# Hand-over from the pool layer to the out-projection: last-unit vector work, first loads, and the order of the sample products

A Trainium2 kernel in raw Bass, reviewed for correctness before it was run.

## The reference

~~~python
import math
import jax, jax.numpy as jnp
from jax import lax
import numpy as np
D_MODEL = 1024
BATCH = 1
SEQ = 2048
DEPTH = 2
DEC_BATCH = 8
DEC_SEQ = 4
PAST_LEN = 1024
PAGE_SIZE = 128
N_A_LAYERS = DEPTH // 2
N_B_LAYERS = DEPTH - N_A_LAYERS
D_A = 2 * D_MODEL
POOL_WINDOWS = (2, 4, 8, 16)
N_POOL_GROUPS = len(POOL_WINDOWS)
G_A = D_A // N_POOL_GROUPS
POOL_BUF = max(POOL_WINDOWS) - 1
N_HEADS = 8
HEAD_DIM = D_MODEL // N_HEADS // 2
KD = 2 * HEAD_DIM
VD = 2 * HEAD_DIM
D_B = N_HEADS * VD
Q_BLOCK = 128
SCALE = HEAD_DIM ** -0.5
EPS = 1e-6
kernel_name = 'yoco_pool_diffattn_decode_step'
def rmsnorm(x, g):
    xf = x.astype(jnp.float32)
    y = xf * lax.rsqrt(jnp.mean(xf * xf, axis=-1, keepdims=True) + EPS)
    return (y * g.astype(jnp.float32)).astype(x.dtype)
def alibi_slopes():
    return jnp.asarray(2.0 ** (-8.0 * np.arange(1, N_HEADS + 1) / N_HEADS), dtype=jnp.float32)
def multiscale_pool(u_ext, pos0):
    b, l, _ = u_ext.shape
    t = l - POOL_BUF
    c = jnp.concatenate([jnp.zeros((b, 1, D_A), jnp.float32), jnp.cumsum(u_ext, axis=1)], axis=1)
    pos = pos0 + jnp.arange(t, dtype=jnp.float32)
    outs = []
    for g, w in enumerate(POOL_WINDOWS):
        sl = slice(g * G_A, (g + 1) * G_A)
        hi = c[:, POOL_BUF + 1:POOL_BUF + 1 + t, sl]
        lo = c[:, POOL_BUF + 1 - w:POOL_BUF + 1 - w + t, sl]
        cnt = jnp.minimum(jnp.float32(w), pos + 1.0)
        outs.append((hi - lo) / cnt[None, :, None])
    pooled = jnp.concatenate(outs, axis=-1)
    return pooled - u_ext[:, POOL_BUF:]
def pool_layer(x, buf, pos0, g_norm, w_in, w_map, scale, w_out):
    b, t, _ = x.shape
    uz = rmsnorm(x, g_norm) @ w_in
    u, z = uz[..., :D_A], uz[..., D_A:]
    u_ext = jnp.concatenate([buf.astype(u.dtype), u], axis=1)
    mix = multiscale_pool(u_ext.astype(jnp.float32), pos0)
    mix = jnp.einsum('btgi,gio->btgo', mix.reshape(b, t, N_POOL_GROUPS, G_A), w_map.astype(jnp.float32))
    mix = (mix.reshape(b, t, D_A) * scale.astype(jnp.float32)).astype(x.dtype)
    y = (mix * jax.nn.silu(z)) @ w_out
    return x + y, u_ext[:, -POOL_BUF:]
def shared_kv(x, g_norm, w_kv):
    b, t, _ = x.shape
    kv = rmsnorm(x, g_norm) @ w_kv
    k = kv[..., :N_HEADS * KD].reshape(b, t, N_HEADS, 2, HEAD_DIM)
    v = kv[..., N_HEADS * KD:].reshape(b, t, N_HEADS, VD)
    return k, v
def diff_attn_prompt(q, k, v, lam):
    b, s = q.shape[:2]
    nblk = s // Q_BLOCK
    slopes = alibi_slopes()
    kf = k.astype(jnp.float32)
    vf = v.astype(jnp.float32)
    kpos = jnp.arange(s, dtype=jnp.float32)
    qb = jnp.moveaxis(q.reshape(b, nblk, Q_BLOCK, N_HEADS, 2, HEAD_DIM), 1, 0)
    starts = jnp.arange(nblk, dtype=jnp.float32) * Q_BLOCK
    def block(args):
        qi, start = args
        sc = jnp.einsum('bqhcd,bkhcd->bhcqk', qi.astype(jnp.float32), kf) * SCALE
        dist = (start + jnp.arange(Q_BLOCK, dtype=jnp.float32))[:, None] - kpos[None, :]
        sc = sc - slopes[:, None, None, None] * dist
        sc = jnp.where(dist >= 0, sc, -jnp.inf)
        p = jax.nn.softmax(sc, axis=-1)
        a = p[:, :, 0] - lam * p[:, :, 1]
        return jnp.einsum('bhqk,bkhv->bqhv', a, vf)
    o = lax.map(block, (qb, starts))
    return jnp.moveaxis(o, 0, 1).reshape(b, s, N_HEADS, VD)
def diff_attn_sample(q, k, v, k_past, v_past, lam):
    p_len = k_past.shape[1]
    t = q.shape[1]
    slopes = alibi_slopes()
    qf = q.astype(jnp.float32)
    s_past = jnp.einsum('bqhcd,bkhcd->bhcqk', qf, k_past.astype(jnp.float32)) * SCALE
    s_new = jnp.einsum('bqhcd,bkhcd->bhcqk', qf, k.astype(jnp.float32)) * SCALE
    tpos = jnp.arange(t, dtype=jnp.float32)
    dist_past = (p_len + tpos)[:, None] - jnp.arange(p_len, dtype=jnp.float32)[None, :]
    dist_new = tpos[:, None] - tpos[None, :]
    s_past = s_past - slopes[:, None, None, None] * dist_past
    s_new = jnp.where(dist_new >= 0, s_new - slopes[:, None, None, None] * dist_new, -jnp.inf)
    p = jax.nn.softmax(jnp.concatenate([s_past, s_new], axis=-1), axis=-1)
    a = p[:, :, 0] - lam * p[:, :, 1]
    return (jnp.einsum('bhqk,bkhv->bqhv', a[..., :p_len], v_past.astype(jnp.float32))
            + jnp.einsum('bhqk,bkhv->bqhv', a[..., p_len:], v.astype(jnp.float32)))
def diff_layer(x, k, v, attend, layer_idx, g_norm, w_in, lq1, lk1, lq2, lk2, subln_g, w_out):
    b, t, _ = x.shape
    lambda_init = 0.8 - 0.6 * math.exp(-0.3 * layer_idx)
    qz = rmsnorm(x, g_norm) @ w_in
    q = qz[..., :D_B].reshape(b, t, N_HEADS, 2, HEAD_DIM)
    z = qz[..., D_B:]
    lam = (jnp.exp(jnp.sum(lq1.astype(jnp.float32) * lk1.astype(jnp.float32)))
           - jnp.exp(jnp.sum(lq2.astype(jnp.float32) * lk2.astype(jnp.float32))) + lambda_init)
    o = attend(q, k, v, lam)
    o = rmsnorm(o, subln_g) * (1.0 - lambda_init)
    y = (o.reshape(b, t, D_B).astype(x.dtype) * jax.nn.silu(z)) @ w_out
    return x + y
def trunk(x, pool_bufs, pos0, attend, norm_a_g, w_in_a, w_map_a, scale_a, w_out_a,
          norm_kv_g, w_kv, norm_b_g, w_in_b, lambda_q1, lambda_k1, lambda_q2, lambda_k2,
          subln_g, w_out_b, norm_f_g):
    new_bufs = []
    k = v = None
    for l in range(DEPTH):
        if l < N_A_LAYERS:
            x, buf = pool_layer(x, pool_bufs[l], pos0, norm_a_g[l], w_in_a[l], w_map_a[l],
                                scale_a[l], w_out_a[l])
            new_bufs.append(buf)
            if l == N_A_LAYERS - 1:
                k, v = shared_kv(x, norm_kv_g, w_kv)
        else:
            j = l - N_A_LAYERS
            x = diff_layer(x, k, v, attend, l, norm_b_g[j], w_in_b[j], lambda_q1[j], lambda_k1[j],
                           lambda_q2[j], lambda_k2[j], subln_g[j], w_out_b[j])
    return rmsnorm(x, norm_f_g), k, v, jnp.stack(new_bufs)
def setup_inputs(seed: int = 0) -> dict:
    key = jax.random.key(seed)
    ks = jax.random.split(key, 32)
    n_pages = PAST_LEN // PAGE_SIZE
    n_used = DEC_BATCH * n_pages
    n_pool = (n_used * 5) // 4
    nrm = jax.random.normal
    f32 = jnp.float32
    page_table = jax.random.permutation(ks[0], n_pool)[:n_used].astype(jnp.int32).reshape(DEC_BATCH, n_pages)
    return {
        'x_prompt': nrm(ks[1], (BATCH, SEQ, D_MODEL), f32),
        'x_sample': nrm(ks[2], (DEC_BATCH, DEC_SEQ, D_MODEL), f32),
        'cache_k': nrm(ks[3], (n_pool, PAGE_SIZE, N_HEADS, KD), f32),
        'cache_v': nrm(ks[4], (n_pool, PAGE_SIZE, N_HEADS, VD), f32),
        'state_pool': nrm(ks[5], (N_A_LAYERS, DEC_BATCH, POOL_BUF, D_A), f32),
        'page_table': page_table,
        'norm_a_g': 1.0 + 0.02 * nrm(ks[6], (N_A_LAYERS, D_MODEL), f32),
        'w_in_a': nrm(ks[7], (N_A_LAYERS, D_MODEL, 2 * D_A), f32) * D_MODEL ** -0.5,
        'w_map_a': nrm(ks[8], (N_A_LAYERS, N_POOL_GROUPS, G_A, G_A), f32) * G_A ** -0.5,
        'scale_a': 1.0 + 0.02 * nrm(ks[9], (N_A_LAYERS, D_A), f32),
        'w_out_a': nrm(ks[10], (N_A_LAYERS, D_A, D_MODEL), f32) * D_A ** -0.5,
        'norm_kv_g': 1.0 + 0.02 * nrm(ks[11], (D_MODEL,), f32),
        'w_kv': nrm(ks[12], (D_MODEL, N_HEADS * (KD + VD)), f32) * D_MODEL ** -0.5,
        'norm_b_g': 1.0 + 0.02 * nrm(ks[13], (N_B_LAYERS, D_MODEL), f32),
        'w_in_b': nrm(ks[14], (N_B_LAYERS, D_MODEL, 2 * D_B), f32) * D_MODEL ** -0.5,
        'lambda_q1': 0.1 * nrm(ks[15], (N_B_LAYERS, HEAD_DIM), f32),
        'lambda_k1': 0.1 * nrm(ks[16], (N_B_LAYERS, HEAD_DIM), f32),
        'lambda_q2': 0.1 * nrm(ks[17], (N_B_LAYERS, HEAD_DIM), f32),
        'lambda_k2': 0.1 * nrm(ks[18], (N_B_LAYERS, HEAD_DIM), f32),
        'subln_g': 1.0 + 0.02 * nrm(ks[19], (N_B_LAYERS, VD), f32),
        'w_out_b': nrm(ks[20], (N_B_LAYERS, D_B, D_MODEL), f32) * D_B ** -0.5,
        'norm_f_g': 1.0 + 0.02 * nrm(ks[21], (D_MODEL,), f32),
    }
def reference(x_prompt, x_sample, cache_k, cache_v, state_pool, page_table,
              norm_a_g, w_in_a, w_map_a, scale_a, w_out_a, norm_kv_g, w_kv,
              norm_b_g, w_in_b, lambda_q1, lambda_k1, lambda_q2, lambda_k2,
              subln_g, w_out_b, norm_f_g):
    b_p, s_p, _ = x_prompt.shape
    zero_bufs = jnp.zeros((N_A_LAYERS, b_p, POOL_BUF, D_A), x_prompt.dtype)
    y_prompt, k_p, v_p, pool_prompt = trunk(
        x_prompt, zero_bufs, 0.0, diff_attn_prompt,
        norm_a_g, w_in_a, w_map_a, scale_a, w_out_a, norm_kv_g, w_kv,
        norm_b_g, w_in_b, lambda_q1, lambda_k1, lambda_q2, lambda_k2, subln_g, w_out_b, norm_f_g)
    db, t_s, _ = x_sample.shape
    n_pages = page_table.shape[1]
    past_len = n_pages * PAGE_SIZE
    k_past = cache_k[page_table].reshape(db, past_len, N_HEADS, 2, HEAD_DIM)
    v_past = cache_v[page_table].reshape(db, past_len, N_HEADS, VD)
    attend_s = lambda q, k, v, lam: diff_attn_sample(q, k, v, k_past, v_past, lam)
    y_sample, k_s, v_s, pool_sample = trunk(
        x_sample, state_pool, float(past_len), attend_s,
        norm_a_g, w_in_a, w_map_a, scale_a, w_out_a, norm_kv_g, w_kv,
        norm_b_g, w_in_b, lambda_q1, lambda_k1, lambda_q2, lambda_k2, subln_g, w_out_b, norm_f_g)
    k_prompt_pages = k_p.reshape(b_p, s_p // PAGE_SIZE, PAGE_SIZE, N_HEADS, KD)
    v_prompt_pages = v_p.reshape(b_p, s_p // PAGE_SIZE, PAGE_SIZE, N_HEADS, VD)
    k_sample_rows = k_s.reshape(db, t_s, N_HEADS, KD)
    v_sample_rows = v_s
    return (y_prompt, y_sample, k_prompt_pages, v_prompt_pages, k_sample_rows, v_sample_rows, pool_prompt, pool_sample)
_drawn_inputs = setup_inputs
def setup_inputs(seed=0):
    import zlib
    import numpy as np
    out = dict(_drawn_inputs(seed))
    spreads = {}
    factors = {'norm_a_g': 2.753,
     'scale_a': 5.222,
     'norm_kv_g': 2.834,
     'norm_b_g': 5.712,
     'lambda_q1': 2.794,
     'lambda_k1': 3.835,
     'lambda_q2': 2.983,
     'lambda_k2': 6.024,
     'subln_g': 8.0,
     'norm_f_g': 2.721}
    for name, (base, spread) in spreads.items():
        noise = np.random.default_rng([zlib.crc32(name.encode()), seed]).standard_normal(out[name].shape)
        drawn = base * np.exp(spread * noise) if base else spread * noise
        out[name] = __import__('jax').numpy.asarray(drawn.astype(out[name].dtype))
    for name, factor in factors.items():
        out[name] = (out[name] * factor).astype(out[name].dtype)
    return out
~~~

## The kernel before

This version passed the check below.

Parts that the change does not touch are left out, as marked.

~~~python
import math
from contextlib import ExitStack
import numpy as np
import concourse.bass as bass
from concourse import mybir
ALU = mybir.AluOpType
ACT = mybir.ActivationFunctionType
F32 = mybir.dt.float32
F32R = mybir.dt.float32r
I32 = mybir.dt.int32
AX_X = mybir.AxisListType.X
ds = bass.ds
P = 128
EPS = 1e-6
class Chain:
    def __init__(self, engine, sem, base, steps=None):
        self.engine, self.sem, self.base, self.n, self.steps = engine, sem, base, 0, steps
    def done(self, instruction):
        self.n += 1
        instruction.then_inc(self.sem, 1)
    def wait(self):
        self.engine.wait_ge(self.sem, self.base + self.n)
# ... lines 23 to 27 left out
class Memory:
    def __init__(self, nc, ctx, part):
        self.nc, self.ctx, self.part, self.sems, self.held = nc, ctx, part, [], ExitStack()
    def sb(self, name, shape, dt=F32):
        return self.ctx.enter_context(self.nc.sbuf_tensor(f"{self.part}_{name}", shape, dt))
    def ps(self, name, shape, dt=F32):
        return self.ctx.enter_context(self.nc.psum_tensor(f"{self.part}_{name}", shape, dt))
    def sem(self, name):
        s = self.held.enter_context(self.nc.semaphore(f"{self.part}_{name}"))
# ... lines 37 to 99 left out
WINDOWS = (2, 4, 8, 16)
DOUBLINGS = (1, 2, 4, 8)
HIST = max(WINDOWS) - 1
FIRST = max(WINDOWS)
WROW = len(DOUBLINGS) + 1 + FIRST
LAYER_B = 1
LAMBDA_INIT = 0.8 - 0.6 * math.exp(-0.3 * LAYER_B)
class Norm:
    def __init__(self, m, blocks, ident, place, slots, junk, small, banks, gain, width, first_in=None, joined=None, ready=0, early=()):
        self.ready, self.early = ready, early
        self.joined, self.joined_in = joined, m.sem("norm_joined_in") if joined else None
# ... lines 111 to 137 left out
    def square(self, act, b):
# ... lines 139 to 141 left out
        n = self.blocks[b][1]
        ring = len(self.slots)
        act.wait_ge(self.x_in[b % ring], 16 * (b // ring) + 16)
        act.wait_ge(self.cleared, 1)
# ... lines 146 to 217 left out
FREE = 1
# ... lines 219 to 222 left out
GROUPS = (1, 2, 3, 0)
NORM_FIRST = {0: 0, **{b: 2 * b for b in range(1, 9)}}
MAP_AT = {1: 0, 2: 1, 3: 2, 6: 3}
A11, A12, A22, S1, S2, S3, S4, A21 = range(8)
X_OF = (A11, S2, A12, S1, S3, A22, S4)
class PoolNorm(Norm):
    def __init__(self, m, blocks, ident, small, slots, rows_main, banks, junk, junk_main, gain, joined):
        super().__init__(m, blocks, ident, None, slots, junk, small, banks, None, slots[0].shape[1], joined=joined)
        self.front, self.rows_main, self.junk_main, self.columns, self.columns_in = 9, rows_main, junk_main, gain, m.sem("norm_gain")
    def slot(self, b):
        return self.slots[b % len(self.slots)] if b < self.front else self.rows_main
    def read_before(self, b):
        return b - len(self.slots) + 1 if b < self.front else b
    def junk_of(self, b):
        return self.junk if b < self.front else self.junk_main
class PoolLayer:
    def __init__(self, nc, ctx, D, K, place, x_sample):
# ... lines 240 to 242 left out
        NG = D["w_map_a"].shape[1]
        DA = D["w_in_a"].shape[2] // 2
        self.DA, self.NG, self.GA = DA, NG, DA // NG
        self.GC = GC = self.GA // P
        KH, TH = KC // 2, 512
        self.KH, self.TH, self.T = KH, TH, 2 * TH
        NB, R, S = D["state_pool"].shape[1], x_sample.shape[0], D["x_prompt"].shape[1]
        self.R, self.SP = R, S // self.T
        EW, SW = HIST + self.T, GC * NB * (HIST + R // NB)
# ... lines 252 to 290 left out
        HD = D["lambda_q1"].shape[1]
# ... lines 292 to 319 left out
    def run(self, nxt):
        nc, D, K = self.nc, self.D, self.K
        m, norm = self.m, self.norm
        KC, KH, TH, T, R, DA, NG, GA, GC = self.KC, self.KH, self.TH, self.T, self.R, self.DA, self.NG, self.GA, self.GC
        NB = D["state_pool"].shape[1]
        TS = R // NB
        EW, STEP = HIST + T, HIST + TS
        SW = GC * NB * STEP
        NW = 3
        VN = 4 * NG
        NU = self.SP * VN
        NM = 7 * NU
        NI = NG * KC
        FIRST_K = 2
        LAM_AT, X_AT, FOLD_AT, LAST = 12, 26, VN + 2, NU - 1
        self.NM, self.NU, self.VN, self.LAST = NM, NU, VN, LAST
        raw_in, map_in, w_in, raw, wsum = self.raw_in, self.map_in, self.w_in, self.raw, self.wsum
        wmap, map_hi, map_lo, wt_hi, wt_lo, wcopy = self.wmap, self.map_hi, self.map_lo, self.wt_hi, self.wt_lo, self.wcopy
# ... lines 338 to 353 left out
        (hi, lo, mm, by_act, by_dve, silu, gated, pooled, seq, old_out, w_summed, x_summed, x_hi, x_lo, zs_made, z_copied,
         z_turned, z_taken, z_gated, halves_made, lead_made) = (m.sem(n) for n in (
             "hi", "lo", "mm", "by_act", "by_dve", "silu", "gated", "pooled", "seq", "old_out", "w_summed", "x_summed", "x_hi",
             "x_lo", "zs_made", "z_copied", "z_turned", "z_taken", "z_gated", "halves_made", "lead_made"))
        self.mm, self.lo, self.by_act, self.by_dve, self.pooled, self.gated, self.z_gated = (
            mm, lo, by_act, by_dve, pooled, gated, z_gated)
        self.out_sem, self.fold_out = out_sem, fold_out
        ident_made, windows_made, state_in, lam_in, dotted, exped, differed, columns_in = (
# ... lines 362 to 371 left out
        CI = len(columns)
        place = lambda t: t[:, :].rearrange("p (i n) -> p i n", i=8)
        fold_place = [place(t) for t in ring]
        def at(n):
            sp, v = divmod(n, VN)
            return sp, GROUPS[v // 4], v % 4 // 2, "uz"[v % 2], n // 2
        def block_of(n, a):
            _, g, h, _, _ = at(n)
            return GC * g + 2 * h + a
        def segments(t):
            return t[:, 0:SW].rearrange("p (s t) -> p s t", t=STEP)
        def quadrant(n, i):
            if i in (1, 5):
                return wsum[:, 1, :, :]
            if i in (3, 4):
                return wsum[:, {3: 0, 4: 2}[i], :, :]
            k, c = {0: (0, 0), 2: (1, 0), 6: (1, 1)}[i]
            return raw[n % 2][:, k * KH:(k + 1) * KH, c * P:(c + 1) * P]
        def out_of(n, q):
            t, a = q // 10 - 1, q % 10 - 1
            if at(n)[3] == "u":
                return ext[a][:, HIST + t * TH:HIST + (t + 1) * TH]
            return z[a][:, t * TH:(t + 1) * TH]
        def pool_length(n):
            sp, g, _, _, _ = at(n)
            return g + 2 + (2 if sp == 0 else 0)
        def pool_steps(n, i):
            slots = (0, 1, 2, 3, 5, 6) if n == LAST - 1 else (0, 1, 2, 3, 5, 6, 7, 8)
            count = 2 * pool_length(n)
            return [k for k in range(count) if slots[k * len(slots) // count] == i]
        def pair_at(unit):
            p, r = divmod(unit - 1, 3)
            return (4 + p, r) if unit >= 1 and p < 4 else (None, None)
        def norm_block_at(n):
            p, r = pair_at(n)
            return 2 * p + 1 + r if p is not None and r < 2 else None
        def map_step(x):
            for g in range(NG):
                at = g * KC + (KC - 1 if g + 1 < NG else KC - 2)
                if x - at in (0, 1):
                    return g, x - at
            return None, None
        def first_norm_steps(x):
            return [(b, x - s) for b, s in NORM_FIRST.items() if 0 <= x - s <= 4]
        def stage_of(p):
            return self.stage[p % 2 if p < 4 else 2]
        def stage_free(eng, p):
            if p in (2, 3):
                eng.wait_ge(x_out[p % 2], 16)
# ... lines 421 to 424 left out
        def row_operand_at(q):
            if q < 7:
                return {0: 3, 1: 4, 3: 5, 4: 6}.get(q)
            return {106: 7, 108: 8, 110: 9, 112: 10, 114: 11, 115: 12, 117: 13}.get(q - 7 * (VN - 16))
        def fold_item(n):
            return n - FOLD_AT if 0 <= n - FOLD_AT < nxt.EARLY else None
        def on_sp(sp):
# ... lines 432 to 434 left out
            def load_w(n):
# ... lines 436 to 440 left out
                sp.dma_start(raw[n % 2][:, :, :], src).then_inc(w_in[n % 2], 16)
            def load_x(y):
                p, i = divmod(y, 7)
                if y >= 2:
# ... lines 445 to 483 left out
            for x in range(NI):
# ... lines 485 to 513 left out
                if x == 24:
                    sp.wait_ge(w_turned, (NG - 1) * KC)
                    sp.wait_ge(u_made, NG - 1)
                    for s in x_out:
                        sp.wait_ge(s, 32)
                    load_x(0)
                    load_x(1)
                if x in (27, 28, 30):
                    load_x({27: 2, 28: 3, 30: 4}[x])
                if x == 29:
                    sp.wait_ge(state_turned, NG)
                    load_w(1)
            for n in range(NU):
                s, g, h, kind, k = at(n)
                if n == 0:
                    load_x(5)
                    load_x(6)
                if n == VN - 2:
                    for out in x_out:
                        sp.wait_ge(out, 64)
                    load_x(7)
                    load_x(8)
                b = norm_block_at(n)
                if b is not None:
# ... lines 538 to 551 left out
                if r == 0:
                    store_x(p)
                if n == VN - 1:
                    for y in (9, 10, 11):
                        load_x(y)
                if n + 2 < NU:
                    sp.wait_ge(lo, 7 * n + 7)
                    if s == 0 and kind == "z":
                        sp.wait_ge(zs_made, k + 1)
                    load_w(n + 2)
                if n == VN - 1:
                    for y in (12, 13):
                        load_x(y)
            nxt.first_loads(sp)
            store(LAST, 0)
            store(LAST, 1)
            sp.wait_ge(old_out, 16)
            sp.wait_ge(u_out, 16 * 2 * GC * NG)
# ... lines 570 to 631 left out
        def on_act(act):
# ... lines 633 to 709 left out
            def x_high(y):
                p, i = divmod(y, 7)
                act.wait_ge(x_in[y % 2], 16 * (y // 2) + 16)
                if p:
                    act.wait_ge(mm, 7 * (VN * p - 1) + i + 1)
                elif i == 0:
                    act.wait_ge(multiplied, (NG - 1) * KC)
# ... lines 717 to 754 left out
            def sample_silu(k):
                act.wait_ge(z_turned, k + 1)
                if k:
                    act.wait_ge(z_gated, k)
                act.activation(zsil[:, :], zt_bank, ACT.Silu).then_inc(z_taken, 1)
            turned_high(0)
# ... lines 761 to 780 left out
            for n in range(NU):
                s, g, h, kind, k = at(n)
                for i in range(7):
# ... lines 784 to 809 left out
                    if x is not None and i == 4:
                        act.wait_ge(columns_in, 16 * CI)
                        act.wait_ge(fold_in[x % 2], 32 * (x // 2) + 32)
                        nxt.scale_parts(act, x, fold_place[x % 2])
                    if n == LAST and i == 5:
                        nxt.first_high(act)
            gate_part(LAST, 21)
            gate_part(LAST, 12)
        def on_dve(dve):
            c = Chain(dve, seq, 0)
# ... lines 820 to 967 left out
            def gate_sample(n):
# ... lines 969 to 971 left out
                for a in range(2):
                    fb = block_of(n, a)
                    x = dve.scalar_tensor_tensor(out=K["mixed"][:, fb, :], in0=K["mixed"][:, fb, :], scalar=K["scale"][:, fb:fb + 1],
                                                 in1=zsil[:, a * R:(a + 1) * R], op0=ALU.mult, op1=ALU.mult)
                x.then_inc(z_gated, 1)
            norm.clear(dve)
            turned_low(0)
# ... lines 979 to 1005 left out
            for n in range(NU):
                s, g, h, kind, k = at(n)
                for i in range(7):
                    q = 7 * n + i
                    if q:
                        results(q - 1)
                    w_low(q + 2)
                    y = row_operand_at(q)
                    if y is not None:
                        x_low(y)
                    if kind == "z":
                        for step in pool_steps(n - 1, i):
                            pool_op(n - 1, step)
                    elif n:
                        for step in pool_steps(n - 2, 7 + i):
                            pool_op(n - 2, step)
                        if i in (2, 3):
                            gate(n - 1, i - 2)
                        if i == 4 and n <= VN:
                            gate_sample(n - 1)
                    b = norm_block_at(n - 1)
                    if b is not None and i == 1:
                        norm_step(b, 1)
                    b = norm_block_at(n)
                    if b is not None and i == 6:
                        norm_step(b, 0)
                    if n == LAST and i == 6:
                        nxt.first_low(dve)
            results(NM - 1)
            gate(LAST, 0)
            gate(LAST, 1)
        def on_pe(pe):
            def turn_w(x):
                if x >= NI:
                    return
                g, k = divmod(x, KC)
                pe.wait_ge(raw_in[NG if g == 0 and k < FIRST_K else g], 16)
                if x >= 2:
                    pe.wait_ge(wt_lo_made, x - 1)
                for j in range(GC):
                    t = pe.transpose(wt_bank[x % 2][:, j * P:(j + 1) * P], self.raw_of(g)[:, k, j * P:(j + 1) * P],
                                     K["ident"][:, :])
                t.then_inc(w_turned, 1)
            def multiply(x):
                g, k = divmod(x, KC)
                pe.wait_ge(wt_lo_made, x + 1)
                if x >= 2:
                    pe.wait_ge(w_copied, x - 1)
                for j in range(GC):
# ... lines 1055 to 1114 left out
            def product(n, i):
                q = 7 * n + i
                pe.wait_ge(lo, q + 1)
                if n % VN == 0:
                    pe.wait_ge(x_lo, 7 * (n // VN) + i + 1)
                wait_bank(n, i)
                begun = i in (2, 4, 6)
# ... lines 1122 to 1127 left out
                x.then_inc(mm, 1)
            def sample_product(n):
                k = n // 2
                if k:
# ... lines 1132 to 1161 left out
            for n in range(NU):
                s, g, h, kind, k = at(n)
                for i in range(7):
                    product(n, i)
                    if s == 0 and kind == "z" and i == 2:
                        sample_product(n)
                    if s == 0 and kind == "z" and i == 4:
                        sample_turn(k)
# ... lines 1170 to 1173 left out
class OutLayer:
    def __init__(self, nc, ctx, D, full, rest, rows_x, early):
        self.nc, self.ctx, self.D, self.full, self.rest, self.rows_x = nc, ctx, D, full, rest, rows_x
        w = D["w_out_a"][0]
        self.KC, self.N = w.shape[0] // P, w.shape[1]
# ... lines 1179 to 1188 left out
    def pair(self, i):
        return (i + self.KC // self.LK // 2) % (self.KC // self.LK)
    def chunks(self, i):
        return range(self.pair(i) * self.LK, (self.pair(i) + 1) * self.LK)
    def load_w(self, sp, i):
        wv = self.D["w_out_a"][0].rearrange("(k p) n -> p k n", p=P)
        sp.dma_start(self.wst[i % 2][:, :, :], wv[:, self.pair(i) * self.LK:(self.pair(i) + 1) * self.LK, :]).then_inc(self.w_sem[i % 2], 16)
    def first_loads(self, sp):
        before = self.before
        for out in before.out_sem:
            sp.wait_ge(out, 16 * before.VN // 2)
        sp.wait_ge(before.mm, 7 * before.LAST + 1)
        self.load_w(sp, 0)
        sp.wait_ge(before.mm, 7 * before.LAST + 2)
        self.load_g(sp, 0, 0, P)
        self.load_g(sp, 1, 1, P)
        for out in before.fold_out:
            sp.wait_ge(out, 16 * self.EARLY // 2)
        self.load_w(sp, 1)
    def first_high(self, act):
        k0, k1 = self.chunks(0)
        act.wait_ge(self.w_sem[0], 16)
        for r, k in enumerate((k0, k1)):
            act.wait_ge(self.before.mm, 7 * self.before.LAST + 3)
            act.activation(self.wh[:, k, :], self.wst[0][:, r, :], ACT.Copy).then_inc(self.w_hi, 1)
        act.wait_ge(self.g_sem[0], 16)
        act.wait_ge(self.before.mm, 7 * self.before.LAST + 4)
        act.activation(self.gh[0][:, k0:, :], self.gst[0][:, k0:, :], ACT.Copy).then_inc(self.g_begun_hi, 1)
    def first_low(self, dve):
        k0, k1 = self.chunks(0)
        for r, k in enumerate((k0, k1)):
            dve.wait_ge(self.w_hi, r + 1)
            dve.tensor_tensor(self.wl[:, k, :], self.wst[0][:, r, :], f32(self.wh[:, k, :]), ALU.subtract).then_inc(self.w_lo, 1)
        dve.wait_ge(self.g_begun_hi, 1)
        dve.tensor_tensor(self.gl[0][:, k0:, :], self.gst[0][:, k0:, :], f32(self.gh[0][:, k0:, :]), ALU.subtract
                          ).then_inc(self.g_begun, 1)
    def run(self, nxt, before, K):
        nc, D, m = self.nc, self.D, self.m
        full, rest, rows_x, KC, N, LK = self.full, self.rest, self.rows_x, self.KC, self.N, self.LK
        wst, gst, w_sem, g_sem, load_g = self.wst, self.gst, self.w_sem, self.g_sem, self.load_g
        CG = 4
        QN = N // CG
        wh, wl = m.sb("w_hi", [P, KC, N], F32R), m.sb("w_lo", [P, KC, N], F32R)
        with ExitStack() as below:
            t = Memory(nc, below, "proj")
            first_wh, first_wl = nxt.first_w = [t.sb(f"first_w_{n}", [P, nxt.KC // 2, nxt.CN], F32R) for n in ("hi", "lo")]
        gh, gl = [], []
        for i in range(2):
            gh.append(m.sb(f"g_hi{i}", [P, KC, P], F32R))
            gl.append(m.sb(f"g_lo{i}", [P, KC, P], F32R))
        xs = [m.sb(f"x{i}", [P, N]) for i in range(2)]
        acc = [m.ps(f"acc{i}", [P, N]) for i in range(2)]
        gs = K["mixed"]
        m.sb("g_sample_room", [P, KC, rest])
        xr = m.sb("x_sample", [P, QN])
        sample_acc = m.ps("sample_acc", [P, QN])
        with ExitStack() as below:
            t = Memory(nc, below, "proj")
            t.ps("rest", [P, 512])
            first_banks = nxt.first_banks = [t.ps(f"first_{n}", [P, 4, P]) for n in ("turn", "rows")]
        x_sem, out_sem = ([m.sem(f"{n}{i}") for i in range(2)] for n in ("x_in", "out"))
# ... lines 1250 to 1256 left out
        self.swept = m.sem("swept")
        w_hi, w_lo, g_hi, g_lo, mm, added, g_begun, xr_in, sample_mm, sample_added, sample_out = (
            m.sem(n) for n in ("whi", "wlo", "ghi", "glo", "mm", "added", "g_begun", "x_sample_in",
                               "sample_mm", "sample_added", "sample_out"))
        assert rest * CG == P
        pairs = full // 2
        place = lambda t: t[:, :, :].rearrange("p k n -> p (k n)")[:, 0:2048].rearrange("p (i n) -> p i n", i=8)
        fold = [place(t) for t in wst]
        EARLY = self.EARLY = 10
        FN = 256
        HK, HN = nxt.KC // 2, nxt.W // 2
# ... lines 1268 to 1288 left out
            gain = gains[nxt.kinds[kd][3]]
            for r, at in ((k, slice(0, 8, 7)), (k + HK, slice(3, 7, 3))):
                act.activation(f[:, at, :], f[:, at, :], ACT.Copy, scale=gain[:, r:r + 1]).then_inc(fold_scaled, 1)
        def sum_parts(dve, x, f):
            dve.wait_ge(fold_scaled, 2 * x + 2)
            for step, (out, a, c) in enumerate(((2, 7, 0), (4, 6, 7), (1, 6, 2), (5, 3, 1))):
                if step >= 2:
                    dve.wait_ge(folded, 4 * x + (1, 3)[step - 2])
                dve.tensor_tensor(f[:, out, :], f[:, a, :], f[:, c, :], ALU.subtract).then_inc(folded, 1)
        self.load_parts, self.store_parts, self.scale_parts, self.sum_parts = load_parts, store_parts, scale_parts, sum_parts
        def items_of(b):
            return range(share[b], share[b + 1]) if b < 15 else range(0)
        def on_pool(pool):
            pool.wait_ge(x_sem[0], 16)
            pool.wait_ge(w_lo, 5)
            pool.wait_ge(sample_mm, 1)
            before.m.clear(pool)
            pool.sem_inc(self.swept, 1)
        def on_sp(sp):
            def load_x(b, s):
                sp.dma_start(xs[s][:, :], D["x_prompt"][0, ds(b * P, P), :]).then_inc(x_sem[s], 16)
            load_x(0, 0)
            load_x(1, 1)
            for j in range(CG):
                sp.dma_start(xr[j * rest:(j + 1) * rest, :], rows_x[:, j * QN:(j + 1) * QN]).then_inc(xr_in, 16)
            for i in range(2, KC // LK):
                sp.wait_ge(w_lo, (i - 1) * LK)
                sp.wait_ge(sample_mm, i - 1)
                self.load_w(sp, i)
                if i in (3, 4):
                    sp.wait_ge(g_lo, i - 2)
                    load_g(sp, i - 1, i - 3, P)
            def load_item(x):
                if x >= EARLY + 2:
                    sp.wait_ge(fold_out[x % 2], 16 * ((x - EARLY) // 2))
                load_parts(sp, x, fold[x % 2], fold_in[x % 2])
            def store_item(x):
                sp.wait_ge(folded, 4 * x + 4)
                store_parts(sp, x, fold[x % 2], fold_out[x % 2])
            def fold_items(b):
                for x in items_of(b):
                    store_item(x)
                    if x + 2 < len(items):
                        load_item(x + 2)
            def step(i, s, ahead, x_ahead):
                sp.wait_ge(added, 2 * i + s + 1)
                dst = D["x1"][ds((2 * i + s) * P, P), :]
                sp.dma_start(dst, xs[s][:, :]).then_inc(out_sem[s], 16)
                if ahead:
                    sp.wait_ge(g_lo, 2 * i + s + 3)
                    load_g(sp, 2 * i + s + 4, s, P)
                if x_ahead:
                    sp.wait_ge(out_sem[s], 16 * i + 16)
                    load_x(2 * i + s + 2, s)
            step(0, 0, True, True)
            sp.wait_ge(w_lo, KC)
# ... lines 1345 to 1348 left out
            sp.wait_ge(sample_added, 1)
            for j in range(CG):
                sp.dma_start(D["x1"][full * P:full * P + rest, j * QN:(j + 1) * QN], xr[j * rest:(j + 1) * rest, :]
                             ).then_inc(sample_out, 16)
            fold_items(1)
# ... lines 1354 to 1373 left out
        def finish(sp):
            for s in range(2):
                sp.wait_ge(out_sem[s], 16 * pairs)
            sp.wait_ge(sample_out, 16 * CG)
        self.finish = finish
        def on_act(act):
            def split(i, s, first=0):
# ... lines 1381 to 1383 left out
                act.activation(gh[s][:, first:, :], gst[s][:, first:, :], ACT.Copy).then_inc(g_hi, 1)
            k0, k1 = self.chunks(0)
            act.wait_ge(before.lo, before.NM)
            act.wait_ge(g_sem[1], 16)
            act.activation(gh[1][:, k0:k1 + 1, :], gst[1][:, k0:k1 + 1, :], ACT.Copy).then_inc(g_begun_hi, 1)
            for i in range(1, KC // LK):
                if i == 2:
                    act.wait_ge(before.gated, before.NU)
                for r, k in enumerate(self.chunks(i)):
                    act.wait_ge(w_sem[i % 2], 16 * (i // 2) + 16)
                    act.activation(wh[:, k, :], wst[i % 2][:, r, :], ACT.Copy).then_inc(w_hi, 1)
                if i == 1:
                    act.activation(gh[1][:, k1 + 1:, :], gst[1][:, k1 + 1:, :], ACT.Copy).then_inc(g_begun_hi, 1)
                if i in (2, 3):
                    act.activation(gh[i - 2][:, 0:k0, :], gst[i - 2][:, 0:k0, :], ACT.Copy).then_inc(g_hi, 1)
            def fold_items(b):
                for x in items_of(b):
# ... lines 1401 to 1428 left out
        def on_dve(dve):
# ... lines 1430 to 1433 left out
            def add(i, s):
                dve.wait_ge(mm, 2 * i + s + 1)
                dve.wait_ge(x_sem[s], 16 * i + 16)
                dve.tensor_tensor(xs[s][:, :], acc[s][:, :], xs[s][:, :], ALU.add).then_inc(added, 1)
            k0, k1 = self.chunks(0)
            def begin(n, s, ks):
                dve.wait_ge(g_begun_hi, n)
                dve.tensor_tensor(gl[s][:, ks, :], gst[s][:, ks, :], f32(gh[s][:, ks, :]), ALU.subtract).then_inc(g_begun, 1)
            begin(2, 1, slice(k0, k1 + 1))
            for i in range(1, KC // LK):
                for r, k in enumerate(self.chunks(i)):
                    dve.wait_ge(w_hi, i * LK + r + 1)
                    dve.tensor_tensor(wl[:, k, :], wst[i % 2][:, r, :], f32(wh[:, k, :]), ALU.subtract).then_inc(w_lo, 1)
                if i == 1:
                    begin(3, 1, slice(k1 + 1, KC))
                if i in (2, 3):
                    s = i - 2
                    dve.wait_ge(g_hi, s + 1)
                    dve.tensor_tensor(gl[s][:, 0:k0, :], gst[s][:, 0:k0, :], f32(gh[s][:, 0:k0, :]), ALU.subtract).then_inc(g_lo, 1)
            def fold_items(b):
                for x in items_of(b):
# ... lines 1455 to 1459 left out
            dve.wait_ge(sample_mm, KC // LK)
            dve.wait_ge(xr_in, 16 * CG)
            dve.tensor_tensor(xr[:, :], sample_acc[:, :], xr[:, :], ALU.add).then_inc(sample_added, 1)
            fold_items(1)
            for b in range(2, full - 2):
# ... lines 1465 to 1494 left out
        def on_pe(pe):
# ... lines 1496 to 1506 left out
            def product(i, s, turns=()):
# ... lines 1508 to 1513 left out
                last.then_inc(mm, 1)
            def sample_product(i):
                pe.wait_ge(w_sem[i % 2], 16 * (i // 2) + 16)
                for r, k in enumerate(self.chunks(i)):
                    for j in range(CG):
                        last = pe.matmul(sample_acc[j * rest:(j + 1) * rest, :], gs[:, k, :], wst[i % 2][:, r, j * QN:(j + 1) * QN],
                                         start=i == r == 0, stop=i == KC // LK - 1 and r == LK - 1)
                last.then_inc(sample_mm, 1)
            pe.wait_ge(before.by_act, 2 * before.NU)
            pe.wait_ge(before.by_dve, 5 * before.LAST + 2)
            for i in range(KC // LK):
                for s in range(2):
                    if i == s == 0:
                        pe.wait_ge(g_begun, 1)
                    elif i == 0:
                        pe.wait_ge(before.by_dve, 5 * before.NU)
                        pe.wait_ge(g_begun, 2)
                    elif i == s == 1:
                        pe.wait_ge(g_begun, 3)
                    elif self.pair(i) == 0:
                        pe.wait_ge(g_lo, s + 1)
                    for r, k in enumerate(self.chunks(i)):
                        if s == 0:
                            pe.wait_ge(w_lo, i * LK + r + 1)
                        last = product_k(s, k, self.chunks(0)[0])
                    if i == KC // LK - 1:
                        last.then_inc(mm, 1)
                if i == 0:
                    pe.wait_ge(before.z_gated, before.VN // 2)
                sample_product(i)
            with pe.Fori(1, pairs - 1) as i:
                product(i, 0)
                product(i, 1)
            product(pairs - 1, 0)
            product(pairs - 1, 1, (0, 1))
        return on_pool, on_sp, on_act, on_dve, on_pe
class Project:
    def __init__(self, nc, ctx, D, K, early, first_x, slot, blocks):
        self.nc, self.ctx, self.D, self.K, self.blocks, self.first_x = nc, ctx, D, K, blocks, first_x
        m = self.m = Memory(nc, ctx, "proj")
        self.KC = D["w_kv"].shape[0] // P
        self.CN = 512
        self.W = D["w_kv"].shape[1] // 2
        self.kinds = [("k", D["w_kv"], 0, 0), ("q", D["w_in_b"][0], 0, 1), ("v", D["w_kv"], 1, 0), ("z", D["w_in_b"][0], 1, 1)]
        self.PARTS = (len(blocks) - 1) // 4
        self.last = self.PARTS * len(self.kinds) * 7
        n = self.KC // 2 * self.CN
        self.raw = [early[:, i * n:(i + 1) * n].rearrange("p (k n) -> p k n", n=self.CN) for i in range(3)]
        h = n // 2
        self.raw_in = [m.sem(f"raw_in{i}") for i in range(4)]
        self.slots = [slot]
        self.early_rows = [slot[:, :], early[:, 2 * n:2 * n + h], early[:, 2 * n + h:3 * n]]
        self.row_sems = [m.sem(f"row_in{i}") for i in range(4)]
# ... lines 1567 to 1576 left out
    def run(self, nxt, before):
        nc, D, K, m, blocks, KC, CN = self.nc, self.D, self.K, self.m, self.blocks, self.KC, self.CN
        PN, NK, last = self.PARTS, len(self.kinds), self.last
        KH, TH, CT = KC // 2, 2 * P, CN // P
        R = blocks[-1][1]
        NBLK = len(blocks)
        NW, NR = 3, 4
# ... lines 1584 to 1600 left out
        xs, sres, sbase = m.sb("x_sample", [P, KC, R]), m.sb("sample_rows", [P, 2, P]), m.sb("sample_base", [P, P])
        self.slots += [rows_room[:, 0:KC * P], rows_room[:, KC * P:2 * KC * P], row3]
        acc_a, acc_b, acc_c = ([m.ps(f"acc_{n}{t}", [P, CN]) for t in range(2)] for n in "abc")
        turn_bank, row_bank = self.first_banks
# ... lines 1605 to 1607 left out
        assert R * CT == P and R * KH <= CN
        norm = Norm(m, blocks, K["ident"], None, self.slots, junk, stats, [row_bank], None, KC * P,
                    self.row_sems, ready=4, early=self.early_rows)
        tile_out = {(q, t): m.sem(f"out{q}{t}") for q in (11, 12, 21, 22) for t in range(2)}
# ... lines 1612 to 1616 left out
        UNITS = PN * NK
        self.swept = m.sem("swept")
        self.mm, self.by_act, self.by_dve, self.bias_made, self.UNITS = mm, by_act, by_dve, bias_made, UNITS
        TILES = [(11, 0), (11, 1), (22, 0), (22, 1), (21, 0), (21, 1), (12, 0), (12, 1)]
        READY = {11: B21, 22: T3, 21: T4, 12: B22}
# ... lines 1622 to 1968 left out
        def on_pe(pe):
# ... lines 1970 to 1981 left out
            def turn_tile(j, q, t):
# ... lines 1983 to 1988 left out
                x.then_inc(k_turned, 1)
            def sample_product(n):
                s = self.raw_slot(n)
                i = n % 7
# ... lines 1993 to 2061 left out
BIG = -1e30
QUAD = 4
class FirstHead:
# ... lines 2065 to 2080 left out
    def first_loads(self, sp):
        HD = self.HD
# ... lines 2083 to 2137 left out
def attention(nc, D, K, S, H, head0, early, slot, nxt, before):
    NB = S // P
    HD = K["HD"]
    VD = P
    SCALE = float(HD) ** -0.5
    CH = 1024
    NP = NB // 2
    NU = H * NP
    NX, NG = 6, 5
    NSC, NAT = 3, 4
    FIRST_KQ = 32
# ... lines 2149 to 2175 left out
    with ExitStack() as ctx:
# ... lines 2177 to 2201 left out
        def on_sp(sp):
            KINDS = (("kT", kk, "hi", "lo"), ("qT", qx, "lo", "hi"), ("qT", qs, "hi", "lo"))
# ... lines 2204 to 2454 left out
def sample_attention(nc, D, K, S, H, NB, TS, first_pages, last, before):
    HD = K["HD"]
    R = NB * TS
    HR = H * TS
    CG = 4
    QUADRANT = P // CG
    ROWS = P
    PAIR = H // CG
    SLOT = 2 * TS
    assert PAIR * SLOT <= QUADRANT and HR == QUADRANT
    NPG, PG = D["page_table"].shape[1], D["cache_k"].shape[1]
    assert PG == P
    PAST = NPG * PG
    KEYS = PAST + TS
    SCALE = float(HD) ** -0.5
    GP = 4
    V_FIRST = first_pages.V_FIRST
    NG = NPG // GP
    HH = H // 2
    with ExitStack() as ctx:
# ... lines 2475 to 2508 left out
        LB = NB - 1
# ... lines 2510 to 2598 left out
        def on_dve(dve):
            CONSTS = 6 + PAIR + 2
# ... lines 2601 to 2626 left out
            def diagonal(b, first):
# ... lines 2628 to 2632 left out
                for comp in range(2):
                    part = slice(comp * HD, (comp + 1) * HD)
                    for i in range(PAIR):
                        at = i * SLOT + comp * TS
                        dve.tensor_copy(qd[part, i * CG:(i + 1) * CG, at:at + TS],
                                        qT[part, i * CG:(i + 1) * CG, ds(b * TS, TS)]).then_inc(q_ready, 1)
                dve.tensor_copy(know[:, :, :], kn[:, :, ds(b * TS, TS)]).then_inc(q_ready, 1)
            def pages(b, gs):
# ... lines 2641 to 2861 left out
class LastLayer:
    def __init__(self, nc, ctx, D, K, full, rest, H, w_hi, squares):
        self.D, self.K, self.full, self.rest, self.H = D, K, full, rest, H
        w = D["w_out_b"][0]
# ... lines 2866 to 2901 left out
    def load_x1(self, sp, b, s, n=P):
        if n < P:
            for rows, cols in zip(self.rest_rows, self.rest_cols):
                sp.dma_start(self.x1[s][rows, 0:self.QN], self.D["x1"][ds(b * P, n), cols]).then_inc(self.x_sem[s], 16)
            return
        sp.dma_start(self.x1[s][0:n, :], self.D["x1"][ds(b * P, n), :]).then_inc(self.x_sem[s], 16)
# ... lines 2908 to 2928 left out
    def sync(self, sp, sample_stored):
# ... lines 2930 to 2933 left out
        def store(b, s, n=P):
            sp.wait_ge(self.done, b + 1)
            if n < P:
                for rows, cols in zip(self.rest_rows, self.rest_cols):
                    sp.dma_start(self.D["ys_rows"][:, cols], self.y[s][rows, 0:self.QN]).then_inc(self.out_sem[s], 16)
                return
            sp.dma_start(self.D["y_rows"][ds(b * P, P), :], self.y[s][:, :]).then_inc(self.out_sem[s], 16)
        load_oz(2, 0)
        load_oz(3, 1)
        for rows, cols in zip(self.rest_rows, self.rest_cols):
            sp.dma_start(self.gq[rows, :], self.D["norm_f_g"][cols].partition_broadcast(rest)).then_inc(self.gq_in, 16)
        store(0, 0)
        load_x1(sp, 2, 0)
# ... lines 2947 to 3097 left out
def program(nc, D):
    S, DM = D["x_prompt"].shape[1:]
    NB, TS = D["x_sample"].shape[:2]
    R = NB * TS
    NT = S + R
    DA = D["w_in_a"].shape[2] // 2
    KC = DM // P
    D["gatedT"] = nc.dram_tensor("gatedT", (DA, NT), F32, kind="Internal").ap()
    D["w_mix"] = nc.dram_tensor("w_mix", (DM, DA), F32, kind="Internal").ap()
    D["x_fold"] = nc.dram_tensor("x_fold", (2, 7, P, 4, KC // 2 * P), F32, kind="Internal").ap()
    D["w_fold"] = nc.dram_tensor("w_fold", (4, 7, P, KC // 2 * 512), F32, kind="Internal").ap()
    for n in ("x1", "q_rows", "z_rows", "o_rows"):
        D[n] = nc.dram_tensor(n, (NT, DM), F32, kind="Internal").ap()
    for n in ("kT_hi", "kT_lo", "qT_hi", "qT_lo"):
        D[n] = nc.dram_tensor(n, (DM, S), F32, kind="Internal").ap()
# ... lines 3113 to 3118 left out
    with ExitStack() as ctx:
        m = Memory(nc, ctx, "all")
        K = {"ident": m.sb("ident", [P, P]), "neglam": m.sb("neg_lambda", [P, 1]), "gain_v": m.sb("gain_v", [P, 1]),
             "gain_kv": m.sb("gain_kv", [P, KC]), "gain_b": m.sb("gain_b", [P, KC])}
        PARTS = 4
        part = S // PARTS
        x1_blocks = [(D["x1"][b * P:(b + 1) * P, :], P) for b in range(S // P)] + [(D["x1"][S:NT, :], R)]
        H = D["cache_k"].shape[2]
        K["HD"] = D["lambda_q1"].shape[1]
        size = 2 * KC * part
        BASE = 17152
# ... lines 3130 to 3175 left out
_INS = ["x_prompt", "x_sample", "cache_k", "cache_v", "state_pool", "page_table", "norm_a_g", "w_in_a", "w_map_a",
        "scale_a", "w_out_a", "norm_kv_g", "w_kv", "norm_b_g", "w_in_b", "lambda_q1", "lambda_k1", "lambda_q2",
        "lambda_k2", "subln_g", "w_out_b", "norm_f_g"]
def kernel(**inputs):
# ... lines 3180 to 3183 left out
    for name in _INS:
        a = np.ascontiguousarray(inputs[name])
        arrays[f"in_{name}"] = a
        D[name] = nc.dram_tensor(f"in_{name}", a.shape, mybir.dt.from_np(a.dtype), kind="ExternalInput").ap()
    (B, S, DM), (DB, TS, _) = inputs["x_prompt"].shape, inputs["x_sample"].shape
    _, page, H, KD = inputs["cache_k"].shape
    VD = inputs["cache_v"].shape[3]
# ... lines 3191 to 3197 left out
    for name, shape in outs.items():
        D[name] = nc.dram_tensor(f"out_{name}", shape, F32, kind="ExternalOutput").ap()
# ... lines 3200 to 3203 left out
~~~

## The change

The change shortens the hand-over between `PoolLayer` and `OutLayer`. The last unit's pooling is packed into four slots, so that DVE can make the first low weight parts one product earlier and the first low row parts after that. The residual and sample-row loads now follow the third weight load, which feeds the critical path. On PE each chunk's sample product is issued right after the `s == 0` products, so the staging buffer is released sooner and the next weight load starts earlier.

~~~diff
--- before.py
+++ after.py
@@ -395,9 +395,9 @@
         def pool_length(n):
             sp, g, _, _, _ = at(n)
             return g + 2 + (2 if sp == 0 else 0)
         def pool_steps(n, i):
-            slots = (0, 1, 2, 3, 5, 6) if n == LAST - 1 else (0, 1, 2, 3, 5, 6, 7, 8)
+            slots = (0, 1, 2, 3) if n == LAST - 1 else (0, 1, 2, 3, 5, 6, 7, 8)
             count = 2 * pool_length(n)
             return [k for k in range(count) if slots[k * len(slots) // count] == i]
         def pair_at(unit):
             p, r = divmod(unit - 1, 3)
@@ -1028,10 +1028,12 @@
                         norm_step(b, 1)
                     b = norm_block_at(n)
                     if b is not None and i == 6:
                         norm_step(b, 0)
+                    if n == LAST and i == 5:
+                        nxt.first_w_low(dve)
                     if n == LAST and i == 6:
-                        nxt.first_low(dve)
+                        nxt.first_g_low(dve)
             results(NM - 1)
             gate(LAST, 0)
             gate(LAST, 1)
         def on_pe(pe):
@@ -1213,13 +1215,15 @@
             act.activation(self.wh[:, k, :], self.wst[0][:, r, :], ACT.Copy).then_inc(self.w_hi, 1)
         act.wait_ge(self.g_sem[0], 16)
         act.wait_ge(self.before.mm, 7 * self.before.LAST + 4)
         act.activation(self.gh[0][:, k0:, :], self.gst[0][:, k0:, :], ACT.Copy).then_inc(self.g_begun_hi, 1)
-    def first_low(self, dve):
+    def first_w_low(self, dve):
         k0, k1 = self.chunks(0)
         for r, k in enumerate((k0, k1)):
             dve.wait_ge(self.w_hi, r + 1)
             dve.tensor_tensor(self.wl[:, k, :], self.wst[0][:, r, :], f32(self.wh[:, k, :]), ALU.subtract).then_inc(self.w_lo, 1)
+    def first_g_low(self, dve):
+        k0 = self.chunks(0)[0]
         dve.wait_ge(self.g_begun_hi, 1)
         dve.tensor_tensor(self.gl[0][:, k0:, :], self.gst[0][:, k0:, :], f32(self.gh[0][:, k0:, :]), ALU.subtract
                           ).then_inc(self.g_begun, 1)
     def run(self, nxt, before, K):
@@ -1306,16 +1310,17 @@
             pool.sem_inc(self.swept, 1)
         def on_sp(sp):
             def load_x(b, s):
                 sp.dma_start(xs[s][:, :], D["x_prompt"][0, ds(b * P, P), :]).then_inc(x_sem[s], 16)
-            load_x(0, 0)
-            load_x(1, 1)
-            for j in range(CG):
-                sp.dma_start(xr[j * rest:(j + 1) * rest, :], rows_x[:, j * QN:(j + 1) * QN]).then_inc(xr_in, 16)
             for i in range(2, KC // LK):
                 sp.wait_ge(w_lo, (i - 1) * LK)
                 sp.wait_ge(sample_mm, i - 1)
                 self.load_w(sp, i)
+                if i == 2:
+                    load_x(0, 0)
+                    load_x(1, 1)
+                    for j in range(CG):
+                        sp.dma_start(xr[j * rest:(j + 1) * rest, :], rows_x[:, j * QN:(j + 1) * QN]).then_inc(xr_in, 16)
                 if i in (3, 4):
                     sp.wait_ge(g_lo, i - 2)
                     load_g(sp, i - 1, i - 3, P)
             def load_item(x):
@@ -1537,11 +1542,12 @@
                             pe.wait_ge(w_lo, i * LK + r + 1)
                         last = product_k(s, k, self.chunks(0)[0])
                     if i == KC // LK - 1:
                         last.then_inc(mm, 1)
-                if i == 0:
-                    pe.wait_ge(before.z_gated, before.VN // 2)
-                sample_product(i)
+                    if i == 0 and s == 0:
+                        pe.wait_ge(before.z_gated, before.VN // 2)
+                    if s == 0:
+                        sample_product(i)
             with pe.Fori(1, pairs - 1) as i:
                 product(i, 0)
                 product(i, 1)
             product(pairs - 1, 0)
~~~

## The check

The check is the build for the chip, then a run in the instruction-level simulator with its race detector on. The run must end, and the outputs must be finite and agree with the reference within bounds. The ways it can end:

A. it passes
B. a data race: two accesses to the same memory (SBUF, PSUM or DRAM) that nothing orders, a PSUM bank conflict among them
C. a semaphore race: a wait that different increments can meet, or an increment or clear that is not ordered with a wait and can change what the wait sees
D. deadlock or hang: instructions wait on each other for ever, whether the build finds the cycle, the simulator stops, or the run times out
E. NaN or inf turns up in an output or on the way
F. wrong values: finite, but they differ from the reference by more than the check allows
G. a read of memory that was never written or still holds another tile's data, or an access out of bounds
H. the build refuses the kernel: no space, an operand or instruction that the hardware rules do not allow, or a check of the builder such as low-precision accumulation
I. the chip stops the program with an error

## The review, before the run

**Pool slots.** The last unit is `LAST = 31` (`NU = 2*16`). Unit 30 has `g = 0` and `sp = 1`, so `pool_length` is 2 and there are 4 steps. They ran in slots 0, 1, 3, 5 and now run in 0, 1, 2, 3. Each step still runs exactly once, and DVE finished unit 30's results at `i == 0`. The order on the chain semaphore is unchanged. Safe.

**Split of `first_low`.** `first_w_low` waits for `w_hi` 1 and 2, then raises `w_lo` to 2. ACT raises `w_hi` in `first_high`, also at `i == 5`, after `mm >= 7*LAST+3`. No cycle shows: the last `w_low` that matters is `q+2` at `i == 4`, so products 5 and 6 already have their low weights.

One doubt remains. `wl` is laid over pool-layer memory. Its first write used to follow `results` of product 5 and now follows only `results` of product 4. If those two chunks overlap an operand of product 5, this is a data race. The omitted layout does not settle it.

**Moved loads.** `xs` and `xr` are written later than before, which is safer for reuse. The loop always reaches `i == 2` (`KC // LK = 8`). The `x_sem` and `xr_in` totals stay the same, and their DVE users (`add` and the sample add) come later. No deadlock: `load_w(2)` needs only `w_lo >= 2` and `sample_mm >= 1`.

**Staging reuse.** `load_w(2)` overwrites `wst[0]`. Its readers are ACT, DVE and `sample_product(0)`, all covered by those two waits. The `s == 1` products appear to read only split parts. Accumulation flags for `sample_acc` are unchanged.

**PSUM.** `sample_product(0)` used to follow `pe.wait_ge(before.by_dve, 5 * before.NU)`. It now follows `by_dve >= 5*LAST+2`, `by_act >= 2*NU`, `g_begun >= 1`, `w_lo >= 2` and `z_gated`, but no longer that wait. If `sample_acc` reuses a bank that DVE still drains from the last unit, PE writes while DVE reads. The Trainium skill's "PSUM — Partial Sum Buffer" says two engines on one bank and quadrant at once is a hardware error. The bank map is not shown.

**Semaphore clear (least trusted).** `on_pool` in `OutLayer` clears every pool-layer semaphore after three waits: `x_sem[0] >= 16`, `w_lo >= 5`, `sample_mm >= 1`. The last is the only direct evidence about PE.

Before the change, PE's order in chunk 0 was:
- `s == 0` products
- `pe.wait_ge(before.by_dve, 5 * before.NU)`
- `s == 1` products
- the `z_gated` wait
- `sample_product(0)`

So `sample_mm == 1` proved that PE had passed every wait on a pool-layer semaphore.

Now the order is `s == 0` products, `z_gated` wait, `sample_product(0)`, and only then the `by_dve` wait for `s == 1`. So `sample_mm` reaches 1 with one wait on `by_dve` still ahead. `by_dve` comes from the pool layer's `m.sem`, so `before.m.clear(pool)` should cover it.

The other two waits do not close the gap:
- `w_lo >= 5` is DVE's first part of chunk 2. It needs `w_hi >= 5`, then `w_sem[0] >= 32`, then `load_w(2)`, which needs `w_lo >= 2` and `sample_mm >= 1`.
- `x_sem[0] >= 16` is issued after the same SP waits.

Neither path contains a PE event later than `sample_product(0)`. `w_lo >= 5` does prove that `by_dve` reached `5*NU`, because DVE runs in order. It does not prove that PE looked before the clear.

In practice PE would probably pass during the `load_w(2)` transfer, but nothing orders it. A late PE would find zero and hang. A race detector should report the clear as unordered with the wait. The pool wait would need evidence from after the `s == 1` wait, such as `sample_mm >= 2`.

**Numerics.** Only scheduling changes, so rounding is the same.

Chances: A 10%, B 23%, C 60%, D 3%, E 1%, F 1%, G 1%, H 0.5%, I 0.5%.

Forecast: C.

## The result

The version failed with a semaphore race.

~~~text
SemaphoreRace: Pool (I-595) clears semaphore 146:pool_by_dve from 160 to 0 and is not ordered after PE (I-20287)'s wait for it >= 160, which this update can make false again: on hardware the wait may pass before that, after it, or never.
~~~

## The repair

A later version passed the same check. Against the failing version:

~~~diff
--- before.py
+++ after.py
@@ -1299,19 +1299,19 @@
                 if step >= 2:
                     dve.wait_ge(folded, 4 * x + (1, 3)[step - 2])
                 dve.tensor_tensor(f[:, out, :], f[:, a, :], f[:, c, :], ALU.subtract).then_inc(folded, 1)
         self.load_parts, self.store_parts, self.scale_parts, self.sum_parts = load_parts, store_parts, scale_parts, sum_parts
         def items_of(b):
             return range(share[b], share[b + 1]) if b < 15 else range(0)
         def on_pool(pool):
             pool.wait_ge(x_sem[0], 16)
             pool.wait_ge(w_lo, 5)
-            pool.wait_ge(sample_mm, 1)
+            pool.wait_ge(sample_mm, 2)
             before.m.clear(pool)
             pool.sem_inc(self.swept, 1)
         def on_sp(sp):
             def load_x(b, s):
                 sp.dma_start(xs[s][:, :], D["x_prompt"][0, ds(b * P, P), :]).then_inc(x_sem[s], 16)
             for i in range(2, KC // LK):
                 sp.wait_ge(w_lo, (i - 1) * LK)
                 sp.wait_ge(sample_mm, i - 1)
                 self.load_w(sp, i)
~~~

## Why

The fault is the move of the first sample product on PE, while `on_pool` keeps its old evidence that PE is done with the pool layer's semaphores.

`on_pool` in `OutLayer` runs `before.m.clear(pool)` after three waits: `pool.wait_ge(x_sem[0], 16)`, `pool.wait_ge(w_lo, 5)` and `pool.wait_ge(sample_mm, 1)`. The clear covers the pool layer's semaphores, `by_dve` among them. PE still waits on `by_dve` inside chunk 0, at `pe.wait_ge(before.by_dve, 5 * before.NU)`. `VN = 4 * NG` is 16 and `SP` is 2, so `NU` is 32 and that wait asks for 160. This is the value in the message.

PE's code order before the change, for `i == 0`:
1. `s == 0` products
2. the wait for `by_dve >= 160`
3. `s == 1` products
4. the `z_gated` wait
5. `sample_product(0)`, which raises `sample_mm` to 1

So `sample_mm >= 1` told Pool that the wait at step 2 had passed. The change puts the `z_gated` wait and `sample_product(i)` under `s == 0`. The order is now `s == 0` products, `z_gated`, `sample_product(0)`, then the wait for 160. `sample_mm` reaches 1 with that wait still ahead of PE.

The other two waits of Pool do not replace the lost evidence. `w_lo` reaches 5 with DVE's first part of chunk 2. That part follows `w_hi`, which needs `w_sem[0] >= 32`, hence `load_w(2)`. SP issues `load_w(2)` after `w_lo >= 2` and `sample_mm >= 1`. `x_sem[0] >= 16` now follows the same SP waits. The last PE event on either path is `sample_product(0)`. Since DVE runs in order, `w_lo >= 5` does show that `by_dve` had reached 160. It does not show that PE had read it. The clear from 160 to 0 is therefore unordered with PE's wait, as the tool states.

The repair is one line: `pool.wait_ge(sample_mm, 2)`. The second increment comes from `sample_product(1)`. PE issues it at `i == 1`, after both passes of chunk 0, and so after the wait for 160. No later wait in the printed `on_pe` code names a pool-layer semaphore. This is a cure and not a silencing: the clear now follows, through a real PE increment, the wait it could have undone. It adds no cycle, because the repaired version ran to its end.

The rest of the change has nothing to do with this message: the four slots of `pool_steps`, the split into `first_w_low` and `first_g_low`, and the later `load_x` and `xr` loads. The repair leaves them all as they were, and that version passed. Moving `sample_product` back behind the `s == 1` products should also remove the race (not run).

The evidence does not show that PE ever actually lagged behind the clear in the simulator. The tool reports missing order, not a wait that failed.

## On a chip

It could do harm on a chip: if Pool cleared `by_dve` before PE had tested it, PE would wait for 160 on a semaphore already at 0 and, with no pool-layer increment of it left, could hang there. That is unlikely in practice, since PE meets the wait right after `sample_product(0)`, while the clear also needs `load_w(2)` and later ACT and DVE work. This rests on the code and on the tool's words "before that, after it, or never"; no chip run is shown.

## The review in hindsight

The review was right, in letter and in cause. The step that decided it was to write out PE's order in chunk 0 before and after the move, and then to ask what `sample_mm == 1` still proves: it "reaches 1 with one wait on `by_dve` still ahead". It then followed the other two waits of Pool back through `load_w(2)` and found no PE event later than `sample_product(0)`. It also kept apart two facts that are easily confused, that `by_dve` had reached its value and that PE had looked at it. Its proposed `sample_mm >= 2` is the repair.

Two other suspicions carried 23% for B: the earlier write of `wl`, and `sample_acc` written before the wait for `5 * before.NU`. The layout and bank map that would settle them are left out of the print. The repaired version keeps both orders and passed, so neither was a fault under this check.

## What to carry to other kernels

When an instruction that raises a semaphore moves earlier in its engine's code, list every wait that it has moved in front of. Then find every consumer that took the increment as proof that those waits had passed, above all a bulk clear of another layer's semaphores. Proof that a semaphore reached its final value is not proof that its waiter read it. For each engine that waits on a semaphore to be cleared, check that the clear follows, directly or through other engines, an increment raised on completion of an instruction that stands after that engine's last wait on it.
